# A change to a kernel

A Trainium2 kernel in raw Bass for eight cores. Each change is traced through the code before it is run; then its result is given, and at the end why.

## The inputs

From the reference program:

~~~python
D_MODEL = 1024
BATCH = 8
SEQ = 2048
DEPTH = 2
DEC_BATCH = 32
DEC_SEQ = 32
PAST_LEN = 1024
CHUNK = 64
LEFT_CHUNKS = 8
BAND = (LEFT_CHUNKS + 1) * CHUNK
Q_BLOCK = 128
HEAD_DIM = 64
A_HEADS = D_MODEL // (2 * HEAD_DIM)
B_HEADS = D_MODEL // HEAD_DIM
D_FF = 4 * D_MODEL
REL_CLIP = 128
ROPE_THETA = 10000.0
EPS = 1e-6
NEG_INF = -1e30
N_A = DEPTH // 2
N_B = DEPTH - N_A
def setup_inputs(seed: int = 0) -> dict:
    key = jax.random.key(seed)
    ks = jax.random.split(key, 20)
    f32 = jnp.float32
    lb = min(LEFT_CHUNKS * CHUNK, PAST_LEN)
    def nrm(k, shape, scale):
        return jax.random.normal(k, shape, f32) * scale
    return {
        "x_prompt": nrm(ks[0], (BATCH, SEQ, D_MODEL), 1.0),
        "x_sample": nrm(ks[1], (DEC_BATCH, DEC_SEQ, D_MODEL), 1.0),
        "cache_a_k": nrm(ks[2], (N_A, DEC_BATCH, PAST_LEN, A_HEADS, 2 * HEAD_DIM), 1.0),
        "cache_a_v": nrm(ks[3], (N_A, DEC_BATCH, PAST_LEN, A_HEADS, 2 * HEAD_DIM), 1.0),
        "cache_b_k": nrm(ks[4], (DEC_BATCH, lb, B_HEADS, HEAD_DIM), 1.0),
        "cache_b_v": nrm(ks[5], (DEC_BATCH, lb, B_HEADS, HEAD_DIM), 1.0),
        "g_attn": 1.0 + nrm(ks[6], (DEPTH, D_MODEL), 0.02),
        "w_a_qkv": nrm(ks[7], (N_A, D_MODEL, 3 * D_MODEL), D_MODEL ** -0.5),
        "a_lambda": nrm(ks[8], (N_A, 4, HEAD_DIM), 0.1),
        "a_subln": 1.0 + nrm(ks[9], (N_A, 2 * HEAD_DIM), 0.02),
        "w_a_o": nrm(ks[10], (N_A, D_MODEL, D_MODEL), D_MODEL ** -0.5),
        "g_kv": 1.0 + nrm(ks[11], (D_MODEL,), 0.02),
        "w_kv": nrm(ks[12], (D_MODEL, 2 * D_MODEL), D_MODEL ** -0.5),
        "w_b_q": nrm(ks[13], (N_B, D_MODEL, D_MODEL), D_MODEL ** -0.5),
        "b_rel": nrm(ks[14], (N_B, B_HEADS, 2 * REL_CLIP + 1), 0.5),
        "w_b_o": nrm(ks[15], (N_B, D_MODEL, D_MODEL), D_MODEL ** -0.5),
        "g_mlp": 1.0 + nrm(ks[16], (DEPTH, D_MODEL), 0.02),
        "w_ff1": nrm(ks[17], (DEPTH, D_MODEL, D_FF), D_MODEL ** -0.5),
        "w_ff2": nrm(ks[18], (DEPTH, D_FF, D_MODEL), 0.5 * D_FF ** -0.5),
        "g_final": 1.0 + nrm(ks[19], (D_MODEL,), 0.02),
    }
~~~

## The kernel

This version passes the check below. Parts that the changes do not touch are left out, as marked.

~~~python
import math
from collections import defaultdict
from contextlib import ExitStack
import numpy as np
import concourse.bass as bass
import concourse.mybir as mybir
from concourse.bass_utils import run_bass_kernel_spmd
F32 = mybir.dt.float32
BF16 = mybir.dt.bfloat16
AF = mybir.ActivationFunctionType
ALU = mybir.AluOpType
AX = mybir.AxisListType
D = 1024
SEQ = 2048
NT = 17
NTOK = NT * 128
# ... lines 17 to 26 left out
M_B = M_A + 34816
M_S = M_B + 34816
M_1 = M_S + 6848
M_2 = M_1 + 17600
M_3 = M_2 + 16448
M_4 = M_3 + 17408
BLOCKS = [(0, 512), (512, 512), (1024, 512), (1536, 512), (2048, 128)]
class Sig:
    def __init__(self, sem, step=1):
        self.sem = sem
        self.step = step
        self.total = 0
        self.base = 0
    def up(self):
        self.total += self.step
        return self.sem, self.step
    def at(self, k):
        return self.base + k * self.step
    def next_phase(self):
        self.base = self.total
def plan_a0():
    steps = []
    for j in range(8):
# ... lines 50 to 56 stand in the diff
    last = {}
    for g in range(count):
        last[9 * (g // ns) + steps[g % ns]["j"]] = g
    need = {}
    for u in range(8):
        for k in range(9):
            g = max(-1, u * ns + (k * (k + 1) // 2 + k if k < 8 else 36) - 7)
            need[g] = max(need.get(g, 0), 136 * u + min(16 * (k + 1), 136))
    weight = [2.5 if steps[g % ns]["first"] else 1.0 for g in range(count)]
    whole = sum(weight[:count - 24])
    mark = {-5: 16, -4: 32, -3: 40, -2: 48}
    m, w = 48, 0.0
    for g in range(-1, count):
        w += weight[g] if g >= 0 else 0.0
        m = max(m, need.get(g, 0), min(total, round(60 + (total - 60) * w / whole)))
        mark[g] = m
    for g in range(count - 2, -1, -1):
        mark[g] = max(mark[g], mark[g + 1] - 7)
    ends = [136 * (q // 9) + min(16 * (q % 9 + 1), 136) for q in range(72)]
    pairs, done = defaultdict(list), defaultdict(list)
    for q, x in enumerate(ends):
        pairs[min(g for g in mark if mark[g] >= x)].append(q)
    for f, g in last.items():
        done[g].append(f)
    return steps, ns, count, last, mark, pairs, done
A0_STEPS, A0_NS, A0_G, A0_LAST, A0_MARK, A0_PAIRS, A0_DONE = plan_a0()
# ... lines 83 to 100 left out
        for n, st in enumerate(steps):
# ... lines 102 to 126 left out
A1_STEPS, A1_NS, A1_G, A1_LAST, A1_MARK, A1_UNITS, A1_DONE, A1_BIASED = plan_a1()
def build_nc():
# ... lines 129 to 142 left out
    wao_d = din("w_a_o", [D, D])
# ... lines 144 to 153 left out
    cs_d = din("c_cs", [128, NT, 64])
# ... lines 155 to 162 left out
    with ExitStack() as es:
# ... lines 164 to 176 left out
        h = place("h", M_H, [128, NT, D], F32)
        A = place("A", M_A, [128, 8, NTOK], BF16)
        B = place("B", M_B, [128, 8, NTOK], BF16)
        cs = place("cs", M_S, [128, NT, 64], F32)
# ... lines 181 to 185 left out
        ss = place("ss", M_S + 6400, [128, NT], F32)
        rstd = place("rstd", M_S + 6496, [128, NT], F32)
# ... lines 188 to 194 left out
        PS_O = psum("pso", [128, 4, 512], F32)
# ... lines 196 to 199 left out
        def obank(k):
            return PS_O[:, k, :]
        cs_in, ident_in, pat_in, lamb_in, gsub_in = dsig("cs_in"), dsig("ident_in"), dsig("pat_in"), dsig("lamb_in"), dsig("gsub_in")
        x_in = [dsig("x_in%d" % t) for t in range(NT)]
# ... lines 204 to 206 left out
        w_in = [dsig("w_in%d" % i) for i in range(4)]
# ... lines 208 to 211 left out
        kst_done, vst_done, v_done, zero_done = sig("kst_done"), sig("vst_done"), sig("v_done"), sig("zero_done")
# ... lines 213 to 246 left out
            e.scalar_tensor_tensor(xn[ROW_SLOT[k]][:], h[:, t, :], rstd[:, t:t + 1], g[:], ALU.mult, ALU.mult).then_inc(*row_done.up())
        def sp_row(e, k, t):
            e.wait_ge(row_done.sem, k + 1)
            e.dma_start_transpose(out=A[:, :, t * 128:(t + 1) * 128], in_=xn[ROW_SLOT[k]][:]).then_inc(*row_in[ROW_SLOT[k]].up())
        def pool_load_w(e, dst, src2d, into):
            v = src2d.rearrange("(k p) n -> p k n", p=128)
            for i in range(4):
                e.dma_start(out=dst[:, i * 2:(i + 1) * 2, :], in_=v[:, i * 2:(i + 1) * 2, :]).then_inc(*into.up())
        def turn_queries(e, t):
            pt = obank(t % 2).bitcast(BF16)
            e.wait_ge(qrot_done.sem, t + 1)
            if t >= 2:
                e.wait_ge(b_done.sem, t - 1)
            for kc in range(8):
                ins = e.transpose(pt[:, kc * 128:(kc + 1) * 128], qr[t % 2][:, kc * 128:(kc + 1) * 128], ident[:])
            ins.then_inc(*qt_done.up())
        def phase_q0(block, load_w, grow, xn, junk, Wq, tcq, tsq, qr, lamb, lamt):
            r4 = "p (g c f) -> p g c f"
            @block.sync
            def _(e):
                def load_x(t):
                    e.dma_start(out=h[:, t, :], in_=x_d[t * 128:(t + 1) * 128, :]).then_inc(*x_in[t].up())
                e.dma_start(out=lamb[:], in_=alam_d.partition_broadcast(128)).then_inc(*lamb_in.up())
# ... lines 270 to 279 stand in the diff
            def _(e):
                e.dma_start(out=ident[:], in_=ident_d).then_inc(*ident_in.up())
                pool_load_w(e, Wq, wqkv_d[:, 0:D], w_in[0])
                e.dma_start(out=mkl[:], in_=mkl_d).then_inc(*pat_in.up())
                e.dma_start(out=mkr[:], in_=mkr_d).then_inc(*pat_in.up())
                e.wait_ge(w_in[0].sem, w_in[0].at(4))
                load_w(e, 0)
                load_w(e, 1)
                for t in range(NT):
                    tc, ts, dst = [x[t % 2][:].rearrange(r4, c=2, f=32) for x in (tcq, tsq, qr)]
                    e.wait_ge(qprod_done.sem, qprod_done.at(2 * t + 2))
                    if t >= 2:
                        e.wait_ge(qt_done.sem, qt_done.at(t - 1))
                    e.tensor_tensor(dst[:, :, 0, :], tc[:, :, 0, :], ts[:, :, 1, :], ALU.subtract)
                    e.tensor_tensor(dst[:, :, 1, :], tc[:, :, 1, :], ts[:, :, 0, :], ALU.add).then_inc(*qrot_done.up())
            @block.vector
            def _(e):
                def norm(t):
                    dve_reciprocal(e, t)
                    if t == 0:
                        e.wait_ge(grow_in.sem, grow_in.at(1))
                    if t >= 2:
                        e.wait_ge(xt_done.sem, xt_done.at(t - 1))
# ... lines 303 to 324 left out
                for t in range(NT + 2):
                    if t < NT:
# ... lines 327 to 334 left out
            def _(e):
# ... lines 336 to 338 left out
                for t in range(NT + 4):
                    if t < NT:
# ... lines 341 to 345 left out
                    if 1 <= t <= NT:
# ... lines 347 to 354 left out
            def _(e):
                def turn_rows(t):
                    pt = obank(2 + t % 2).bitcast(BF16)
# ... lines 358 to 360 left out
                    for kc in range(8):
                        ins = e.transpose(pt[:, kc * 128:(kc + 1) * 128], xn[t % 2][:, kc * 128:(kc + 1) * 128], ident[:])
                    ins.then_inc(*xt_done.up())
                def project(t):
                    if t == 0:
                        e.wait_ge(w_in[0].sem, w_in[0].at(4))
# ... lines 367 to 375 left out
                for t in range(NT + 1):
                    if t < NT:
# ... lines 378 to 383 left out
        def phase_q1(block, Wq, G, T16):
            nq = 8 * len(BLOCKS)
            @block.sync
            def _(e):
                for t in range(NT):
# ... lines 389 to 402 left out
            def _(e):
                e.wait_ge(gwa_in.sem, gwa_in.at(0))
                for t in range(NT):
                    dve_row(e, 34 + t, t, growa)
            @block.scalar
            def _(e):
                for n_ in range(nq):
                    (c0, n), c = BLOCKS[n_ // 8], n_ % 8
                    e.wait_ge(q_done.sem, q_done.at(n_ + 1))
                    e.activation(out=B[:, c, c0:c0 + n], in_=obank(n_ % 4)[:, 0:n], func=AF.Copy).then_inc(*b_done.up())
            @block.tensor
            def _(e):
                e.wait_ge(w_in[1].sem, w_in[1].at(0))
                e.wait_ge(relu_done.sem, relu_done.at(0))
                for n_ in range(nq):
                    (c0, n), c = BLOCKS[n_ // 8], n_ % 8
                    if c == 0:
                        for t in range(c0 // 128, (c0 + n) // 128):
# ... lines 421 to 423 left out
                    for kc in range(8):
                        ins = e.matmul(obank(n_ % 4)[:, 0:n], Wq[:, kc, c * 128:(c + 1) * 128], A[:, kc, c0:c0 + n],
# ... lines 426 to 428 left out
        def phase_a0(block, load_w, KT, Vx, PT, W, CK, CV, OC, SQ, ON, TC, TS, KST, VST, K16, Wo):
            def pair_cols(k):
                return (k * 256, 256) if k < 8 else (SEQ, 128)
            def f_kv(q):
                return PS_O[:, 2 + q % 2, :]
            @block.sync
            def _(e):
                def pair_out(q):
                    v, k = q // 9, q % 9
                    c0, n = pair_cols(k)
                    e.wait_ge(k16_done.sem, k16_done.at(q + 1))
                    e.dma_start_transpose(out=KT[v % 2][:, c0:c0 + n].rearrange("p (i t) -> p i t", t=128), in_=K16[q % 2][:, 0:n]).then_inc(*kt_in[q % 2].up())
                    e.wait_ge(krot_done.sem, krot_done.at(q + 1))
                    e.dma_start(out=ak_d[c0:c0 + n, v * 128:(v + 1) * 128].rearrange("(i p) d -> p i d", p=128),
                                in_=KST[q % 2][:, 0:n].rearrange("p (i d) -> p i d", d=128)).then_inc(*kout[q % 2].up())
                    e.wait_ge(vst_done.sem, vst_done.at(q + 1))
                    e.dma_start(out=av_d[c0:c0 + n, v * 128:(v + 1) * 128].rearrange("(i p) d -> p i d", p=128),
                                in_=VST[q % 2][:, 0:n].rearrange("p (i d) -> p i d", d=128)).then_inc(*vout[q % 2].up())
                def block_out(f):
                    c0, n = pair_cols(f % 9)
                    e.wait_ge(on_done.sem, on_done.at(f + 1))
                    e.dma_start_transpose(out=B[:, f // 9, c0:c0 + n].rearrange("p (i t) -> p i t", t=128),
                                          in_=ON[f % 3][:, 0:n // 128, :].rearrange("p i d -> p (i d)")).then_inc(*bt_in[f % 3].up())
                for g in range(-5, A0_G + 5):
# ... lines 453 to 456 left out
                    if g == A0_G - 18:
# ... lines 458 to 460 left out
            def _(e):
                def load_cache(u, x):
                    if u and x == 0:
                        e.wait_ge(pv_done.sem, pv_done.at(A0_NS * u))
                    e.dma_start(out=CK[:, x, :], in_=cakt_d[u][:, x, :]).then_inc(*ck_in[0].up())
                    e.dma_start(out=CV[:, x, :, :], in_=cavx_d[u][:, x, :, :]).then_inc(*cv_in[0].up())
                def rotate(q):
                    c0, n = pair_cols(q % 9)
                    tc, ts, dst = [x[q % 2][:, 0:n].rearrange("p (g c f) -> p g c f", c=2, f=32) for x in (TC, TS, KST)]
# ... lines 470 to 472 left out
                    e.tensor_tensor(dst[:, :, 0, :], tc[:, :, 0, :], ts[:, :, 1, :], ALU.subtract)
                    e.tensor_tensor(dst[:, :, 1, :], tc[:, :, 1, :], ts[:, :, 0, :], ALU.add).then_inc(*krot_done.up())
# ... lines 475 to 478 left out
                def values16(q):
                    v, k = q // 9, q % 9
                    c0, n = pair_cols(k)
                    e.wait_ge(vst_done.sem, vst_done.at(q + 1))
                    if v >= 2:
                        e.wait_ge(pv_done.sem, pv_done.at(A0_NS * (v - 1)))
                    e.tensor_copy(Vx[v % 2][:, 2 * k:2 * k + n // 128, 0:128], VST[q % 2][:, 0:n].rearrange("p (i d) -> p i d", d=128)).then_inc(*v_done.up())
                def squares(f):
                    n = 2 if f % 9 < 8 else 1
                    e.wait_ge(diff_done.sem, diff_done.at(4 * f + 4))
                    if f:
                        e.wait_ge(sum_done.sem, sum_done.at(f))
                    e.tensor_tensor(SQ[:, 0:n, :], OC[f % 3][:, 0:n, 0:129], OC[f % 3][:, 0:n, 0:129], ALU.mult).then_inc(*square_done.up())
                def power(f):
                    e.wait_ge(sum_done.sem, sum_done.at(f + 1))
                    e.tensor_tensor(S4[f % 2][:, 6:8], S4[f % 2][:, 4:6], half[:], ALU.pow).then_inc(*pow_done.up())
                for g in range(-5, A0_G + 5):
                    for q in A0_PAIRS[g]:
                        rotate(q)
                    for f in A0_DONE[g - 1]:
                        squares(f)
                    for f in A0_DONE[g - 2]:
                        power(f)
                    for q in A0_PAIRS[g]:
# ... lines 503 to 517 stand in the diff
                    c0, n = pair_cols(q % 9)
                    m, t0 = n // 128, 2 * (q % 9)
                    e.wait_ge(kv_done.sem, kv_done.at(q + 1))
                    if q >= 2:
                        e.wait_ge(krot_done.sem, krot_done.at(q - 1))
                    src = f_kv(q)[:, 0:n].rearrange("p (i g f) -> p i g f", i=m, f=32)
                    cosb = cs[:, t0:t0 + m, 0:32].unsqueeze(2).broadcast_to([128, m, 4, 32])
                    sinb = cs[:, t0:t0 + m, 32:64].unsqueeze(2).broadcast_to([128, m, 4, 32])
                    e.tensor_tensor(TC[q % 2][:, 0:n].rearrange("p (i g f) -> p i g f", i=m, f=32), src, cosb, ALU.mult).then_inc(*kprod_done.up())
                    e.tensor_tensor(TS[q % 2][:, 0:n].rearrange("p (i g f) -> p i g f", i=m, f=32), src, sinb, ALU.mult).then_inc(*kprod_done.up())
                    if q >= 2:
                        e.wait_ge(v_done.sem, v_done.at(q - 1))
                        e.wait_ge(vout[q % 2].sem, vout[q % 2].at(q // 2))
                    e.tensor_copy(VST[q % 2][:, 0:n], f_kv(q)[:, 256:256 + n]).then_inc(*vst_done.up())
                def differ(f):
                    n = 2 if f % 9 < 8 else 1
                    oc, s4 = OC[f % 3], S4[f % 2]
                    e.wait_ge(fin_act.sem, fin_act.at(f + 1))
                    if f >= 2:
                        e.wait_ge(on_done.sem, on_done.at(f - 1))
                    e.reciprocal(s4[:, 0:n], oc[:, 0:n, 257]).then_inc(*diff_done.up())
                    e.wait_ge(diff_done.sem, diff_done.at(4 * f + 1))
                    e.scalar_tensor_tensor(s4[:, 2:2 + n], oc[:, 0:n, 128], neglam[:, 0:1], s4[:, 0:n], ALU.mult, ALU.mult).then_inc(*diff_done.up())
# ... lines 541 to 560 left out
                e.memset(half[:], -0.5).then_inc(*zero_done.up())
                for i in range(2):
                    e.memset(Vx[i][:, :, 128:129], 1.0).then_inc(*zero_done.up())
                e.wait_ge(zero_done.sem, zero_done.at(3))
                for g in range(-5, A0_G + 5):
# ... lines 566 to 574 left out
            def _(e):
                def take_block(f):
# ... lines 577 to 580 left out
                    e.activation(out=OC[f % 3][:, 0:n, :], in_=PS_O[:, 0:n, 0:258], func=AF.Copy).then_inc(*fin_act.up())
                for g in range(A0_G):
                    st = A0_STEPS[g % A0_NS]
# ... lines 584 to 592 left out
            def _(e):
# ... lines 594 to 615 left out
                def scores(g):
                    u, st = g // A0_NS, A0_STEPS[g % A0_NS]
                    s, kt = PS_S[g % 2], KT[u % 2]
                    if st["kind"] == "keys":
                        if st["i"] == st["j"]:
                            need_keys(9 * u + st["i"])
                        if g >= 2:
                            e.wait_ge(exp_done.sem, exp_done.at(g - 1))
                        for b in range(2):
                            kb, q0 = 2 * st["i"] + b, st["j"] * 256
                            n = 128 if st["diag"] and b else 256
                            q0 += 256 - n
                            for a in range(2):
                                ins = e.matmul(s[:, a, b * 256:b * 256 + n], kt[64 * a:64 * a + 64, kb * 128:(kb + 1) * 128],
                                               B[64 * a:64 * a + 64, u, q0:q0 + n], start=True, stop=not st["diag"])
                            if st["diag"]:
                                for a in range(2):
                                    ins = e.matmul(s[:, a, b * 256:b * 256 + 64], mkl[64 * a:64 * a + 64, 0, :], mkr[64 * a:64 * a + 64, 0, 0:64],
                                                   start=False, stop=True)
                    elif st["kind"] == "new":
                        need_keys(9 * u + 8)
                        e.wait_ge(exp_done.sem, exp_done.at(g - 1))
                        for a in range(2):
                            e.matmul(s[:, a, 0:128], kt[64 * a:64 * a + 64, SEQ:SEQ + 128], B[64 * a:64 * a + 64, u, SEQ:SEQ + 128], start=True, stop=False)
                        for a in range(2):
                            ins = e.matmul(s[:, a, 0:128], mkl[64 * a:64 * a + 64, 1, :], mkr[64 * a:64 * a + 64, 1, :], start=False, stop=True)
# ... lines 642 to 653 stand in the diff
                    u, st = g // A0_NS, A0_STEPS[g % A0_NS]
                    f, pt, vx = 9 * u + st["j"], PT[g % 3], Vx[u % 2]
                    e.wait_ge(exp_done.sem, exp_done.at(g + 1))
                    if st["first"] and f:
                        e.wait_ge(fin_act.sem, fin_act.at(f))
                    if st["kind"] == "keys":
                        if st["i"] == st["j"]:
                            e.wait_ge(v_done.sem, v_done.at(9 * u + st["i"] + 1))
                        for i in range(2):
                            for b in range(2):
                                if st["diag"] and b > i:
                                    continue
                                c = b * 256 + (i * 128 if not (st["diag"] and b) else 0)
                                for a in range(2):
                                    ins = e.matmul(PS_O[:, i, a * 129:a * 129 + 129], pt[:, a, c:c + 128], vx[:, 2 * st["i"] + b, :],
                                                   start=(st["first"] and b == 0 and a == 0), stop=(st["diag"] and b == i), skip_group_check=True)
                    elif st["kind"] == "new":
                        e.wait_ge(v_done.sem, v_done.at(9 * u + 9))
                        for a in range(2):
# ... lines 673 to 684 stand in the diff
                e.wait_ge(a_done.sem, a_done.at(0))
                for g in range(-5, 0):
                    fill(g)
                    if g < -3:
                        turn_queries(e, g + 20)
                e.wait_ge(qprod_done.sem, qprod_done.at(0))
                e.wait_ge(b_done.sem, b_done.at(0))
                scores(0)
                scores(1)
                for g in range(A0_G):
                    if g + 2 < A0_G:
                        scores(g + 2)
                    fill(g)
                    values(g)
            next_phase()
        def phase_a1(block, load_w, load_cache, G, T16, KT, V, PT, W, CK, CV, ON, KST, VST, Wo):
            def f_bank(n):
                return PS_O[:, 2 + n % 2, :]
            def o_bank(f):
                return PS_O[:, f % 2, 0:260].rearrange("p (i a d) -> p i a d", i=2, a=2)
            def block_cols(f):
                return (f % 9 * 256, 256) if f % 9 < 8 else (SEQ, 128)
            def wait_unit(e, n):
# ... lines 708 to 717 left out
            def _(e):
                def unit_out(n):
                    u, i = n // 9, n % 9
                    if i in (6, 8):
                        c0, m = (0, 512) if i == 6 else (512, 128)
                        e.wait_ge(kst_done.sem, kst_done.at(2 * u + i // 2 - 2))
                        e.dma_start(out=bkt_d[u * 128:(u + 1) * 128, c0:c0 + m], in_=KST[:, c0:c0 + m]).then_inc(*kout[i // 2 - 3].up())
                    if i in (7, 8):
                        c0, m = (0, 512) if i == 7 else (512, 128)
                        e.wait_ge(vst_done.sem, vst_done.at(2 * u + i - 6))
                        e.dma_start(out=bv_d[c0:c0 + m, u * 128:(u + 1) * 128].rearrange("(i p) d -> p i d", p=128),
                                    in_=VST[:, c0:c0 + m].rearrange("p (i d) -> p i d", d=128)).then_inc(*vout[i - 7].up())
                def block_out(f):
                    c0, n = block_cols(f)
                    e.wait_ge(o_done.sem, o_done.at(f + 1))
                    e.dma_start_transpose(out=B[:, f // 9, c0:c0 + n].rearrange("p (i t) -> p i t", t=128),
                                          in_=ON[f % 4][:, 0:n]).then_inc(*bt_in[f % 4].up())
                for g in range(-2, A1_G + 3):
                    for n in A1_UNITS[g - 1]:
                        unit_out(n)
                    for f in A1_DONE[g - 2]:
# ... lines 739 to 747 left out
            def _(e):
                def keys16(u, i):
                    c0, n = ((0, 512), (512, 128))[i]
                    e.wait_ge(kst_done.sem, kst_done.at(2 * u + i + 1))
                    e.tensor_copy(KT[u % 2][:, 1536 + c0:1536 + c0 + n], KST[:, c0:c0 + n]).then_inc(*kt_pool.up())
                def values16(u, i):
                    c0, n = ((0, 512), (512, 128))[i]
                    e.wait_ge(vst_done.sem, vst_done.at(2 * u + i + 1))
                    e.tensor_copy(V[u % 2][:, 12 + 4 * i:12 + 4 * i + n // 128, :, 0:64],
                                  VST[:, c0:c0 + n].rearrange("p (i a d) -> p i a d", a=2, d=64)).then_inc(*v_pool.up())
                for g in range(-3, A1_G + 2):
# ... lines 759 to 771 left out
                    if g > 0 and g % A1_NS == 0 and g // A1_NS < 8:
                        load_cache(e, g // A1_NS)
                    if g == 7 * A1_NS + 2:
                        e.wait_ge(pv_done.sem, pv_done.at(7 * A1_NS))
                        load_half(e, Wo[1], wbo_d, 1)
                    if g == A1_G - 9:
                        e.wait_ge(unit_done.sem, unit_done.at(72))
                        load_half(e, Wo[0], wbo_d, 0)
            @block.vector
            def _(e):
# ... lines 782 to 803 left out
                def values_out(n):
# ... lines 805 to 807 left out
                        e.tensor_copy(V[u % 2][:, 2 * i - 2:2 * i + 2, :, 0:64], f_bank(n).rearrange("p (i a d) -> p i a d", a=2, d=64)).then_inc(*v_dve.up())
                        return
                    if i == 8:
                        e.wait_ge(kst_done.sem, kst_done.at(2 * u + 2))
                    c0, m, src = (0, 512, f_bank(n)) if i == 7 else (512, 128, f_bank(n)[:, 128:256])
                    if u:
                        e.wait_ge(vout[i - 7].sem, vout[i - 7].at(u))
                        e.wait_ge(v_pool.sem, v_pool.at(2 * u + i - 8))
                    e.tensor_copy(VST[:, c0:c0 + m], src).then_inc(*vst_done.up())
                def finish(f):
                    m = block_cols(f)[1] // 128
                    o, r = o_bank(f)[:, 0:m], R[f % 2][:].rearrange("p (i a) -> p i a", a=2)[:, 0:m]
                    e.wait_ge(pv_done.sem, pv_done.at(A1_LAST[f] + 1))
                    e.reciprocal(r, o[:, :, :, 64]).then_inc(*fin_dve.up())
                    if f >= 4:
                        e.wait_ge(bt_in[f % 4].sem, bt_in[f % 4].at(f // 4))
                    e.wait_ge(fin_dve.sem, fin_dve.at(f + 1))
                    e.tensor_tensor(ON[f % 4][:].rearrange("p (i a d) -> p i a d", a=2, d=64)[:, 0:m], o[:, :, :, 0:64],
                                    r.unsqueeze(3).broadcast_to([128, m, 2, 64]), ALU.mult).then_inc(*o_done.up())
                e.wait_ge(q_done.sem, q_done.at(0))
                for i in range(2):
                    e.memset(V[i][:, :, :, 64:65], 1.0).then_inc(*zero_done.up())
                e.wait_ge(g_done.sem, g_done.at(0))
# ... lines 831 to 838 stand in the diff
                        if n % 9 in (1, 3, 5, 7):
                            values_out(n)
# ... lines 841 to 846 stand in the diff
                    st = A1_STEPS[g % A1_NS]
                    n = st["cols"]
                    if st["kind"] == "far":
                        e.wait_ge(qk_done.sem, qk_done.at(g + 1))
                    else:
                        e.wait_ge(sb_done.sem, sb_done.at(A1_BIASED[g]))
                    if g >= 3:
                        e.wait_ge(pv_done.sem, pv_done.at(g - 2))
                    e.activation(out=PT[g % 3][:, :, 0:n], in_=PS_S[g % 2][:, :, 0:n], func=AF.Exp, scale=0.125).then_inc(*exp_done.up())
                def keys_out(n):
                    u, i = n // 9, n % 9
                    e.wait_ge(unit_done.sem, unit_done.at(n + 1))
                    if i < 6:
                        e.activation(out=KT[u % 2][:, 256 * i:256 * i + 512], in_=f_bank(n), func=AF.Copy).then_inc(*kt_act.up())
                        return
                    c0, m = (0, 512) if i == 6 else (512, 128)
                    if u:
                        e.wait_ge(kout[i // 2 - 3].sem, kout[i // 2 - 3].at(u))
                        e.wait_ge(kt_pool.sem, kt_pool.at(2 * u + i // 2 - 4))
                    e.activation(out=KST[:, c0:c0 + m], in_=f_bank(n)[:, 0:m], func=AF.Copy).then_inc(*kst_done.up())
                for g in range(-2, A1_G):
                    if g == 0:
                        wait_row(e, 49)
# ... lines 870 to 876 left out
            def _(e):
# ... lines 878 to 882 left out
                def project(c):
# ... lines 884 to 896 left out
                    elif i == 8 and r < 8:
                        kc, cost = r, 1
                        ins = e.matmul(f_bank(n)[:, 0:128], w[:, kc, 0:128], A[:, kc, SEQ:SEQ + 128], start=(kc == 0), stop=(kc == 7))
                    else:
                        t, c0 = (2 * i - 2 + r // 8, r // 8 * 128) if i < 8 else (16, 128)
                        kc, cost = r % 8, 1
                        ins = e.matmul(f_bank(n)[:, c0:c0 + 128], A[:, kc, t * 128:(t + 1) * 128], w[:, kc, 128:256], start=(kc == 0), stop=(kc == 7))
# ... lines 904 to 919 left out
                def scores(g):
# ... lines 921 to 924 left out
                    if st["kind"] == "new":
                        need_keys(u, 16)
                        for a in range(2):
                            e.matmul(s[:, a, 0:128], kt[64 * a:64 * a + 64, SEQ:SEQ + 128], B[64 * a:64 * a + 64, u, SEQ:SEQ + 128], start=True, stop=False)
                        for a in range(2):
                            ins = e.matmul(s[:, a, 0:128], mkl[64 * a:64 * a + 64, 1, :], mkr[64 * a:64 * a + 64, 1, :], start=False, stop=True)
                    elif st["kind"] == "cache":
                        e.wait_ge(ck_in[0].sem, ck_in[0].at(u))
                        for x in range(4):
                            for b in range(4):
                                for a in range(2):
                                    ins = e.matmul(s[:, a, x * 128 + b * 32:x * 128 + b * 32 + 32], CK[64 * a:64 * a + 64, x, b * 128:(b + 1) * 128],
                                                   B[64 * a:64 * a + 64, u, SEQ + 32 * x:SEQ + 32 * x + 32], start=True, stop=True)
                    else:
                        if st["kind"] == "near":
                            need_keys(u, 2 * st["j"] + 1)
                        for kb, c, t0, n in st["parts"]:
                            masked = [c + n - 64] if st["kind"] == "far" else []
                            q0 = st["j"] * 256 + t0
                            for a in range(2):
                                ins = e.matmul(s[:, a, c:c + n], kt[64 * a:64 * a + 64, kb * 128:(kb + 1) * 128], B[64 * a:64 * a + 64, u, q0:q0 + n],
# ... lines 946 to 950 left out
                def values(g):
                    u, st = g // A1_NS, A1_STEPS[g % A1_NS]
                    f, pt, v = 9 * u + st["j"], PT[g % 3], V[u % 2]
                    o = o_bank(f)
                    e.wait_ge(exp_done.sem, exp_done.at(g + 1))
                    if st["first"] and f >= 2:
                        e.wait_ge(o_done.sem, o_done.at(f - 1))
                    if st["kind"] == "new":
                        need_values(u, 16)
                        for a in range(2):
                            ins = e.matmul(o[:, 0, a, :], pt[:, a, 0:128], v[:, 16, a, :], start=(a == 0), stop=False, skip_group_check=True)
                    elif st["kind"] == "cache":
                        e.wait_ge(cv_in[0].sem, cv_in[0].at(u))
                        for b in range(4):
                            for a in range(2):
                                for x in range(4):
                                    ins = e.matmul(o[32 * x:32 * x + 32, 0, a, :], pt[:, a, x * 128 + b * 32:x * 128 + b * 32 + 32], CV[:, x, b, a, :],
                                                   start=False, stop=(b == 3), skip_group_check=True)
                    else:
                        if st["kind"] == "near":
                            need_values(u, 2 * st["j"] + 1)
                        for k, (kb, c, t0, n) in enumerate(st["parts"]):
                            for i in range(n // 128):
                                tile = t0 // 128 + i
                                for a in range(2):
                                    ins = e.matmul(o[:, tile, a, :], pt[:, a, c + i * 128:c + i * 128 + 128], v[:, kb, a, :],
# ... lines 977 to 983 stand in the diff
                    fill(g)
                scores(0)
                scores(1)
                for g in range(A1_G):
# ... lines 988 to 993 stand in the diff
            @block.sync
            def _(e):
                for t in range(NT):
                    sp_row(e, k0 + t, t)
            @block.gpsimd
            def _(e):
                load_first(e)
            @block.tensor
            def _(e):
                e.wait_ge(w_in[2 + l].sem, w_in[2 + l].at(0))
                for t in range(NT):
                    if t % 2 == 0:
                        f = 63 + t // 2
                        for i in range(3 if l == 0 else 4):
                            e.wait_ge(bt_in[i].sem, bt_in[i].at((f - i) // 3 - 23 if l == 0 else (f - i) // 4 - 17))
                    if t >= 2:
                        e.wait_ge(h_done.sem, h_done.at(t - 1))
                    for nh in range(2):
                        for kc in range(8):
                            w = Wo[:, kc, nh * 512:(nh + 1) * 512] if l == 0 else Wo[nh][:, kc, :]
                            ins = e.matmul(PS_S[t % 2][:, nh, :], B[:, kc, t * 128:(t + 1) * 128], w, start=(kc == 0), stop=(kc == 7))
                    ins.then_inc(*proj_done.up())
            @block.vector
            def _(e):
                for t in range(NT + 1):
                    if t < NT:
# ... lines 1020 to 1031 left out
            def _(e):
                e.wait_ge(pv_done.sem, pv_done.at(0))
                for t in range(NT):
# ... lines 1035 to 1038 left out
        def phase_mlp(block, l, k0, W1, W2, H1, load_group, load_next):
# ... lines 1040 to 1043 left out
            def _(e):
                if l == 0:
                    e.wait_ge(on_done.sem, on_done.at(0))
                    e.dma_start(out=growb[:], in_=g_attn_d[1].partition_broadcast(128)).then_inc(*gwb_in.up())
                    e.wait_ge(row_done.sem, k0 + NT)
# ... lines 1049 to 1051 left out
                    for t in range(NT):
                        sp_row(e, k0 + NT + t, t)
                else:
                    e.wait_ge(sb_done.sem, sb_done.at(0))
                    e.dma_start(out=growa[:], in_=g_fin_d.partition_broadcast(128)).then_inc(*gwa_in.up())
                    for t in range(NT):
# ... lines 1058 to 1062 left out
            def _(e):
                def squares(i):
                    c0, n = BLOCKS[work[i][1]]
# ... lines 1066 to 1082 left out
            def _(e):
                def relus(i):
                    c0, n = BLOCKS[work[i][1]]
# ... lines 1086 to 1105 left out
            def _(e):
                def next_row(t):
# ... lines 1108 to 1115 left out
                    if l == 0:
                        dve_row(e, k0 + NT + t, t, growb)
# ... lines 1118 to 1121 left out
                for i, (fg, bi) in enumerate(work):
                    for tt in range(tiles[i]):
                        t = BLOCKS[bi][0] // 128 + tt
                        e.wait_ge(down_done.sem, down_done.at(downs[i] + tt + 1))
                        if fg:
                            e.wait_ge(h_done.sem, h_done.at((fg - 1) * NT + t + 1))
# ... lines 1128 to 1130 left out
                next_row(NT - 1)
            @block.tensor
            def _(e):
                def up(i):
                    fg, bi = work[i]
                    c0, n = BLOCKS[bi]
                    if bi == 0:
                        e.wait_ge(w1_in[fg % 2].sem, w1_in[fg % 2].at(4 * (fg // 2 + fg % 2)))
                    if fg == 0:
                        for t in range(c0 // 128, (c0 + n) // 128):
                            wait_row(e, k0 + t)
                    for fc in range(8):
                        k = i * 8 + fc
                        if k >= 4:
                            e.wait_ge(relu_done.sem, relu_done.at(k - 3))
                        for kc in range(8):
                            ins = e.matmul(obank(fc % 4)[:, 0:n], W1[fg % 2][:, kc, fc * 128:(fc + 1) * 128], A[:, kc, c0:c0 + n],
                                           start=(kc == 0), stop=(kc == 7))
                        ins.then_inc(*up_done.up())
# ... lines 1150 to 1165 left out
                for s in [fin_act, vst_done] if l == 0 else [o_done, kst_done, vst_done, kt_act, v_dve]:
                    e.wait_ge(s.sem, s.total)
                e.wait_ge(h_done.sem, h_done.at(0))
                up(0)
                for i in range(len(work)):
                    if i + 1 < len(work):
                        up(i + 1)
                    down(i)
            next_phase()
        def load_w0(e, v):
            if v >= 2:
                e.wait_ge(kv_done.sem, kv_done.at(9 * (v - 1)))
            for i in range(2):
                src = wqkv_d[:, D + i * D + v * 128:D + i * D + (v + 1) * 128]
                e.dma_start(out=W0[v % 2][:, :, i * 128:(i + 1) * 128], in_=src.rearrange("(k p) n -> p k n", p=128)).then_inc(*wkv_in[v % 2].up())
        def load_w1(e, u):
            if u >= 2:
                e.wait_ge(unit_done.sem, unit_done.at(9 * (u - 1)))
            for i in range(2):
                src = wkv_d[:, i * D + u * 128:i * D + (u + 1) * 128]
                e.dma_start(out=W0[u % 2][:, :, i * 128:(i + 1) * 128], in_=src.rearrange("(k p) n -> p k n", p=128)).then_inc(*wkv_in[u % 2].up())
        def load_cache1(e, u):
            if u:
# ... lines 1189 to 1194 stand in the diff
                e.dma_start(out=dst[:, i * 4:(i + 1) * 4, :], in_=v[:, i * 4:(i + 1) * 4, nh * 512:(nh + 1) * 512]).then_inc(*w_in[3].up())
        def load_first0(e):
            e.wait_ge(pv_done.sem, pv_done.at(0))
            pool_load_w(e, W1[0], wff1_d[0][:, 0:1024], w1_in[0])
            e.wait_ge(proj_done.sem, proj_done.at(8))
            pool_load_w(e, W2[0], wff2_d[0][0:1024, :], w2_in[0])
        def load_first1(e):
            e.wait_ge(sb_done.sem, sb_done.at(0))
            pool_load_w(e, W1[0], wff1_d[1][:, 0:1024], w1_in[0])
            e.wait_ge(proj_done.sem, proj_done.at(NT))
            pool_load_w(e, W2[0], wff2_d[1][0:1024, :], w2_in[0])
        def load_group(e, l, fg):
            if fg == 1:
                e.wait_ge(proj_done.sem, proj_done.at(0))
            else:
                e.wait_ge(up_done.sem, up_done.at((fg - 1) * 5 * 8))
            pool_load_w(e, W1[fg % 2], wff1_d[l][:, fg * 1024:(fg + 1) * 1024], w1_in[fg % 2])
            if fg >= 2:
                e.wait_ge(down_done.sem, down_done.at((fg - 1) * NT))
            pool_load_w(e, W2[fg % 2], wff2_d[l][fg * 1024:(fg + 1) * 1024, :], w2_in[fg % 2])
        def load_wq1(e, downs):
            e.wait_ge(down_done.sem, down_done.at(3 * NT))
            pool_load_w(e, Wq, wbq_d, w_in[1])
# ... lines 1218 to 1227 left out
        Vx = places("Vx", 2, M_1 + 8704, 4416, [128, NT, 129], BF16)
        KT1 = places("KT1", 2, M_1, 8800, [128, NTOK], BF16)
        V1 = places("V1", 2, M_1 + 4352, 8800, [128, NT, 2, 65], BF16)
# ... lines 1231 to 1235 left out
        TC = places("TC", 2, M_3 + 8192, 1024, [128, 256], F32)
        TS = places("TS", 2, M_3 + 10240, 1024, [128, 256], F32)
# ... lines 1238 to 1247 left out
        PT = places("PT", 3, M_4, 2048, [128, 2, 512], BF16)
# ... lines 1249 to 1278 left out
def _const_tables():
    half = 32
    inv = 1.0 / (10000.0 ** (np.arange(half, dtype=np.float32) / half))
    pos = np.zeros((128, NT), np.float32)
# ... lines 1283 to 1299 left out
def kernel(x_prompt, x_sample, cache_a_k, cache_a_v, cache_b_k, cache_b_v,
# ... lines 1301 to 1332 left out
    y_p = np.stack([R[c]["y"][:SEQ] for c in range(N_CORES)])
    y_s = np.concatenate([R[c]["y"][SEQ:].reshape(4, 32, D) for c in range(N_CORES)])
    ak_p = np.stack([R[c]["ak"][:SEQ].reshape(SEQ, 8, 128) for c in range(N_CORES)])[None]
    av_p = np.stack([R[c]["av"][:SEQ].reshape(SEQ, 8, 128) for c in range(N_CORES)])[None]
    ak_s = np.concatenate([R[c]["ak"][SEQ:].reshape(4, 32, 8, 128) for c in range(N_CORES)])[None]
    av_s = np.concatenate([R[c]["av"][SEQ:].reshape(4, 32, 8, 128) for c in range(N_CORES)])[None]
# ... lines 1339 to 1345 left out
~~~

## The check

Each version is built for the chip and then run in the instruction-level simulator with its race detector on. The run must end, and the outputs must be finite and agree with the reference within bounds. A version can fail by a data race, a semaphore race, a deadlock, NaN or inf, wrong values, a read of memory that it has not written, or a refusal by the build. The simulator fills memory that was never written with NaN and refuses most reads of bytes that still belong to an earlier tile.

## Change 1, to the kernel above

~~~diff
--- before.py
+++ after.py
@@ -50,7 +50,7 @@
         for i in range(j + 1):
             steps.append(dict(kind="keys", j=j, i=i, first=(i == 0), diag=(i == j), cols=384 if i == j else 512))
     steps.append(dict(kind="new", j=8, i=0, first=True, diag=False, cols=128))
-    for i in (0, 2):
+    for i in (0, 4):
         steps.append(dict(kind="cache", j=8, i=i, first=False, diag=False, cols=512))
     ns, total = len(steps), 8 * 136
     count = 8 * ns
@@ -270,10 +270,10 @@
                 load_x(0)
                 e.dma_start(out=grow[:], in_=g_attn_d[0].partition_broadcast(128)).then_inc(*grow_in.up())
                 load_x(1)
+                e.wait_ge(w_in[0].sem, w_in[0].at(4))
+                load_x(2)
                 e.dma_start(out=cs[:], in_=cs_d).then_inc(*cs_in.up())
-                for t in range(2, NT):
-                    if t == 5:
-                        e.wait_ge(w_in[0].sem, w_in[0].at(4))
+                for t in range(3, NT):
                     load_x(t)
                 e.dma_start(out=gsubr[:], in_=asub_d.partition_broadcast(128)).then_inc(*gsub_in.up())
             @block.gpsimd
@@ -503,15 +503,17 @@
                         values16(q)
                         if q % 9 == 8 and q // 9 + 2 < 8:
                             load_w(e, q // 9 + 2)
-                    if 0 <= g < A0_G and g % A0_NS in (2, 8, 14, 20):
-                        load_cache(g // A0_NS, g % A0_NS // 6)
-                    if g == A0_G - 16:
+                    if 0 <= g < A0_G and g % A0_NS in (2, 7, 12, 17):
+                        load_cache(g // A0_NS, g % A0_NS // 5)
+                    if g == A0_G - 23:
                         e.wait_ge(kv_done.sem, kv_done.at(72))
+                        load_part(e, Wo, wao_d, w_in[2], 0)
+                    if g == A0_G - 18:
                         for i in range(2):
                             e.wait_ge(kt_in[i].sem, kt_in[i].at(36))
                             e.wait_ge(kout[i].sem, kout[i].at(36))
                             e.wait_ge(vout[i].sem, vout[i].at(36))
-                        pool_load_w(e, Wo, wao_d, w_in[2])
+                        load_part(e, Wo, wao_d, w_in[2], 1)
             @block.vector
             def _(e):
                 def products(q):
@@ -642,12 +644,13 @@
                     else:
                         e.wait_ge(ck_in[0].sem, ck_in[0].at(4 * u + 4))
                         e.wait_ge(exp_done.sem, exp_done.at(g - 1))
-                        for x in range(2):
-                            c0 = SEQ + 32 * (st["i"] + x)
-                            for b in range(8):
+                        for x in range(4):
+                            c0 = SEQ + 32 * x
+                            for b in range(4):
+                                kb = st["i"] + b
                                 for a in range(2):
-                                    ins = e.matmul(s[:, a, x * 256 + b * 32:x * 256 + b * 32 + 32],
-                                                   CK[64 * a:64 * a + 64, st["i"] + x, b * 128:(b + 1) * 128],
+                                    ins = e.matmul(s[:, a, x * 128 + b * 32:x * 128 + b * 32 + 32],
+                                                   CK[64 * a:64 * a + 64, x, kb * 128:(kb + 1) * 128],
                                                    B[64 * a:64 * a + 64, u, c0:c0 + 32], start=True, stop=True)
                     ins.then_inc(*qk_done.up())
                 def values(g):
@@ -673,12 +676,12 @@
                             ins = e.matmul(PS_O[:, 0, a * 129:a * 129 + 129], pt[:, a, 0:128], vx[:, 16, :], start=(a == 0), stop=False, skip_group_check=True)
                     else:
                         e.wait_ge(cv_in[0].sem, cv_in[0].at(4 * u + 4))
-                        for b in range(8):
+                        for b in range(4):
+                            kb = st["i"] + b
                             for a in range(2):
-                                for x in range(2):
-                                    s32 = 32 * (st["i"] + x)
-                                    ins = e.matmul(PS_O[s32:s32 + 32, 0, a * 129:a * 129 + 129], pt[:, a, x * 256 + b * 32:x * 256 + b * 32 + 32],
-                                                   CV[:, st["i"] + x, b, :], start=False, stop=(b == 7), skip_group_check=True)
+                                for x in range(4):
+                                    ins = e.matmul(PS_O[32 * x:32 * x + 32, 0, a * 129:a * 129 + 129], pt[:, a, x * 128 + b * 32:x * 128 + b * 32 + 32],
+                                                   CV[:, x, kb, :], start=False, stop=(kb == 7), skip_group_check=True)
                     ins.then_inc(*pv_done.up())
                 e.wait_ge(zero_done.sem, zero_done.at(3))
                 e.wait_ge(pat_in.sem, pat_in.at(0))
@@ -831,8 +834,6 @@
                 wait_row(e, 49)
                 wait_row(e, 50)
                 for g in range(-3, A1_G + 2):
-                    for f in A1_DONE[g - 1]:
-                        finish(f)
                     if 0 <= g + 2 < A1_G:
                         bias(g + 2)
                     for n in A1_UNITS[g]:
@@ -841,6 +842,8 @@
                     for n in A1_UNITS[g - 1]:
                         if n % 9 == 8:
                             values_out(n)
+                    for f in A1_DONE[g - 1]:
+                        finish(f)
             @block.scalar
             def _(e):
                 def weights(g):
@@ -977,7 +980,6 @@
                                                    start=(st["first"] and k == 0 and i == 0 and a == 0),
                                                    stop=(st["kind"] == "near" and k == tile), skip_group_check=True)
                     ins.then_inc(*pv_done.up())
-                e.wait_ge(zero_done.sem, zero_done.at(2))
                 e.wait_ge(b_done.sem, b_done.at(0))
                 e.wait_ge(h_done.sem, h_done.at(0))
                 for g in range(-3, 0):
@@ -988,6 +990,8 @@
                     if g + 2 < A1_G:
                         scores(g + 2)
                     fill(g)
+                    if g == 0:
+                        e.wait_ge(zero_done.sem, zero_done.at(2))
                     values(g)
             next_phase()
         def phase_out(block, l, k0, Wo, load_first):
@@ -1189,6 +1193,10 @@
                 e.wait_ge(pv_done.sem, pv_done.at(A1_NS * u))
             e.dma_start(out=CK1[:], in_=cbkt_d[u]).then_inc(*ck_in[0].up())
             e.dma_start(out=CV1[:], in_=cbvx_d[u]).then_inc(*cv_in[0].up())
+        def load_part(e, dst, src2d, into, x):
+            v = src2d.rearrange("(k p) n -> p k n", p=128)
+            for i in (2 * x, 2 * x + 1):
+                e.dma_start(out=dst[:, i * 2:(i + 1) * 2, :], in_=v[:, i * 2:(i + 1) * 2, :]).then_inc(*into.up())
         def load_half(e, dst, src2d, nh):
             v = src2d.rearrange("(k p) n -> p k n", p=128)
             for i in range(2):
~~~

### Trace

1. Hunks in order.
- `plan_a0`: cache steps carry `i` 0 and 4 instead of 0 and 2.
- `phase_q0` sync: the wait on `w_in[0]` moves ahead of `load_x(2)` and the `cs` load.
- `phase_a0` gpsimd: CK/CV slices load at g%39 = 2, 7, 12, 17. `Wo` loads in two parts, at A0_G-23 and A0_G-18.
- `phase_a0` cache scores and values: all four sequences with four key blocks per step. They touch PS_S, CK, PT, CV and PS_O bank 0.
- `phase_a1` vector: `finish` moves to the end of the iteration (PS_O banks 0 and 1, R, ON, `o_done`).
- `phase_a1` tensor: the `zero_done` wait moves to just before `values(0)`.
- New helper `load_part`.

2. Plan numbers. Each unit has 36 key steps, one new step and two cache steps, so A0_NS is 39 and A0_G is 312, unchanged. `cols` stays 512, `first` stays False, and `last` for j=8 stays at step 38 of the unit. Marks, pairs and done lists are therefore unchanged.

3. q0 wait. Could sync hang on `w_in[0].at(4)` (64)? Pool issues the `ident` load, then `pool_load_w(e, Wq, ..., w_in[0])`, four DMAs, with no wait before them. Nothing there needs x or `cs`, so the wait is met. All four increments are needed for 64, so no partial set meets it. `load_x(2)`, `cs` and x 3 to 16 follow, each tile once. Later arrival of `cs` only delays readers of `cs_in`. Closed.

4. Cache loads. The indices are 2//5=0, 7//5=1, 12//5=2, 17//5=3, so all four slices load. For unit 1, x=0 comes at g=41 behind `pv_done.at(39)`. Values 0 to 38 are then complete, and so are unit 0's scores, which precede them, so CK and CV are free. Both cache steps wait `ck_in[0].sem, ck_in[0].at(4 * u + 4)`, and values wait the same count on `cv_in`. Did the new step order need a stronger wait, since step 37 now reads all four x? The count 4u+4 already covers all four slices, and the next unit's increments are held behind `pv_done`. Closed.

5. Cache scores. Columns are x*128 + b*32: the first is 0:32, the last (3,3) is 480:512, with 16 disjoint strips per a. `kb` runs 0..3 then 4..7, so CK columns reach 1024 exactly. The B columns are SEQ+32x. Each matmul has start and stop, so none adds to another. A later start in the bank clears only bits, not data, as the Trainium skill's PSUM page states. Operands for each a start at partition 64a on both sides. The buffer is guarded by `exp_done.at(g - 1)`, the exponential of g-2. Closed.

6. Cache values. The lhsT strip `pt[:, a, x * 128 + b * 32: ...+32]` matches the score layout. The output is partitions 32x, a legal column tile with M=32, and the rhs is `CV[:, x, kb, :]`, 129 wide. Does each quadrant hold a valid base? The new step writes all 128 partitions with start only at a=0; a=1 finds clear bits, overwrites and sets them. Both cache steps then use `start=False`, so all four quadrants add eight blocks over the two steps, with stop at kb 7 in the second. No start occurs in bank 0 between: fills go to `PS_O[:, 2 + q % 2, :]`. `take_block` reads after the last step's `pv_done`. Each (x, kb) pair is counted once. Values hold.

7. `Wo` part 0 at g=289. Can Pool hang on `kv_done.at(72)` there? Weight per unit is 9*2.5+30 = 52.5. `whole` covers 288 steps: 7*52.5 + 5*2.5 + 10 = 390. The running weight reaches 390 at g=287, so mark[287]=1088; at 286 it is round(60+1028*389/390)=1085. Thus q=71, end 1088, is in pairs[287], and q=70, end 1080, in pairs[284]. Pool has already run `rotate(71)` at 287, which takes products made only after vector waits for `kv_done` 72. The wait at 289 is already met.

8. What does part 0 overwrite? `load_part` with x=0 writes chunks 0:4, 8192 bytes per partition; x=1 writes 4:8. The placement of `Wo` and W is in left-out lines. TC stands at M_3+8192 and two W slots of [128,8,256] bf16 take 8192 bytes, which fits W at M_3 and `Wo` over it. On that layout part 0 lies on W alone; `kv_done` 72 says the last reads of W are complete, and `load_w` stops at v=7. The printed lines show no conflicting reader.

9. Part 1 at g=294. It keeps the waits for `kt_in`, `kout`, `vout` at 36 each. `kout` at 36 implies `krot_done` 72 and `k16_done` 72, both of which sync waits for first, so TC, TS and KST are finished. `values16(71)` ran on Pool at 287. `power(67)` at 289 waits for `sum_done` 68, which vector raises only after waiting for Pool's `squares(67)` of 288, so the read of VST is complete before the DMA; neither this position nor the former 296 has a printed `v_done` wait before it, and the move takes away no wait that this read needs.

10. Can sync be kept from `pair_out(71)` by Pool standing at 294? The exact sync offsets are left out. Block ends near there are 282 (f=66), 287 (f=67), 293 (f=68). Pool's `squares(67)` and `power(67)` run at 288 and 289, and `squares(68)` at 294 ahead of the wait. Only a sync order placing `block_out(68)` before `pair_out(71)` would block; that needs a pair delay about six steps longer than the block delay. Nothing printed suggests it.

11. `w_in[2]` still gets four increments on one engine, and `phase_out` waits for the total. `load_part` is defined in `build_nc`, beside `load_half`, with matching arguments.

12. `finish` moved. Take f ending at L: vector iteration L+1 now runs `bias(L+3)` and value copies first. `bias(L+3)` needs scores(L+3), issued in tensor iteration L+1 before `values(L+1)`; the copies need fill up to L+1, also earlier. Can the tensor stall before that on `o_done` of f? Only the first step of f+2 waits for it, at L+2 or later because f+1 has at least one step. Scores(L+3) need the exponential of L+1, whose bias, if it has one, came at iteration L-1. The `vout` and `v_pool` waits concern the prior unit. No cycle. The banks stay guarded by `o_done.at(f - 1)`, and the last f is still reached at g=A1_G, inside the range.

13. `zero_done` moved. Only `values` reads column 64 of V; it first runs at g=0, directly after the new wait. Did the old wait also order fill's writes to PS_O banks 2 and 3? Their former reader is scalar in q1, and `b_done.at(0)` remains. PS_S readers are covered by `h_done.at(0)`, still ahead of fill and scores. Vector's q1 rows write xn, consumed through the sync transposes; the left-out lines 421 to 423 presumably hold the row waits of the query matmuls. The memsets need only `q_done.at(0)`, so the wait ends.

14. Weighing. No certain fault is met. The riskiest new access is part 0 of `Wo` at g=289 over W; `e.wait_ge(kv_done.sem, kv_done.at(72))` closes it, given the placement inferred in step 8. The remaining doubt is the hidden sync order and hidden placements. The forecast is a pass.

Verdict before the run: it passes the check (chance of passing: 88 in 100).

### Result

The version passed the check.

## Why change 1 passed

A near version failed with a semaphore race:

~~~text
SemaphoreRace: SP (I-145) waits for semaphore $137 w_in0 >= 48, which can be met by Pool (I-166) (incremented it to 16), Pool (I-167) (incremented it to 32), Pool (I-168) (incremented it to 48) and also by Pool (I-167) (incremented it to 32), Pool (I-168) (incremented it to 48), Pool (I-169) (incremented it to 64): on hardware the wait may pass after either.
~~~

From that version to this one:

~~~diff
--- before.py
+++ after.py
@@ -271,5 +271,5 @@
                 e.dma_start(out=grow[:], in_=g_attn_d[0].partition_broadcast(128)).then_inc(*grow_in.up())
                 load_x(1)
-                e.wait_ge(w_in[0].sem, w_in[0].at(3))
+                e.wait_ge(w_in[0].sem, w_in[0].at(4))
                 load_x(2)
                 e.dma_start(out=cs[:], in_=cs_d).then_inc(*cs_in.up())
~~~

The easiest place to break was the new SP wait in `phase_q0`: `e.wait_ge(w_in[0].sem, w_in[0].at(4))`, placed before `load_x(2)`. `pool_load_w` puts four DMAs on `w_in[0]`, each adding 16, so the full total is 64. The wait asks for 64, and only all four completions together reach it. The `Wq` load comes after nothing but the `ident` load on Pool, with no printed wait before it, so SP cannot hang there.

The near version asked for `at(3)`, which is 48. The message says Pool I-166, I-167 and I-168 can meet that, and so can I-167, I-168 and I-169. Four DMAs are in flight on one semaphore, so 48 does not name which of them have finished. The rule comes from the message, and the Trainium skill's DMA page agrees: the writes of DMAs through the same engine are not ordered, and with DMAs sharing a semaphore an intermediate count does not tell which bytes have landed. The kernel before the change also waited for `at(4)`, only later, at t == 5, so moving the wait kept the count that protects it.

The other moves keep full-count or in-order waits: `kv_done.at(72)` before the first half of `Wo`, and `zero_done.at(2)` before the first `values(0)`.

On a chip. No chip run of this version is shown, and a pass in the simulator leaves that open.

The trace in hindsight. The forecast was right. Step 3 decided it: 64 on `w_in[0]` needs all four increments, "so no partial set meets it", which is exactly what separates this version from the near one.

Steps 2 and 7 count 39 steps per unit, 312 in all, a weight of 52.5 per unit and 390 for the first 288 steps, and mark[287]=1088.

Step 8 rested on an inferred placement of `Wo` and W. Step 10 rested on left-out sync offsets. Step 13 presumed row waits in left-out lines. The pass settles these for the simulator: no race, no overwrite of live data and no hang was reported there.

To carry over. When a wait on a semaphore shared by several DMAs in flight is moved or retargeted, check that each increment it does not count is ordered after the wait or after the increments it counts; otherwise a smaller multiple of 16 can be met by different sets of DMAs.
